# Transformer block with gated linear recurrence, Fourier mixing and squared-ReLU MLP

A Trainium2 kernel in Tile, and a series of changes to it. Each change is traced through the code, then its result is given.

The kernel normalises and modulates 1024 latent and 256 context tokens, mixes them with a Fourier branch over the latents and a bidirectional gated recurrence over eight heads, merges both branches, and applies an MLP. Most matrix operands are split into F32R high and low parts and multiplied in three passes that accumulate in PSUM. `Stream` loads and splits weight pages ahead of use, while `Gemvs` computes the remaining modulation vectors a few steps per head. The pools `const`, `wp`, `sm` and `pg` stay open throughout, and `xp`, `lp` and `yp` follow one another in the remaining SBUF. Tile derives the semaphores from tile accesses and releases slots after their last readers, with one early section scheduled by hand.

## The kernel

This version passes the check below.

~~~python
import math
from contextlib import ExitStack, contextmanager
import numpy as np
import concourse.bass as bass
import concourse.tile as tile
from concourse import mybir
from concourse._compat import with_exitstack
from concourse.masks import make_identity
F32 = mybir.dt.float32
F32R = mybir.dt.float32r
BF16 = mybir.dt.bfloat16
I32 = mybir.dt.int32
AF = mybir.ActivationFunctionType
ALU = mybir.AluOpType
P = 128
D = 1024
T = 1024
TC = 256
TL = T + TC
KT = 8
FF = 4096
HB = 512
NK = 258
PAGE = 1032
EPS = 1e-6
PRIO = 600
GC0 = math.sqrt(2.0 / math.pi)
GC1 = GC0 * 0.044715
V_C, V_CC, V_GMIX, V_GMLP, V_CW, V_CB, V_BA, V_BX, V_LAM = 0, 8, 16, 24, 32, 64, 72, 88, 104
V_SH1, V_SC1, V_SH2, V_SC2 = 120, 128, 136, 144
NV = 152
WIN_UY, WIN_UF, WIN_GA, WIN_GB = 8, 16, 20, 28
def f32(ap):
    return ap.bitcast(F32)
@with_exitstack
def block_kernel(es: ExitStack, tc: tile.TileContext, a, out):
    nc = tc.nc
    V, S, PE = nc.vector, nc.scalar, nc.tensor
    dma = nc.sync.dma_start
    const = es.enter_context(tc.tile_pool(name="const", bufs=1))
    wp = es.enter_context(tc.tile_pool(name="wp", bufs=3))
    sm = es.enter_context(tc.tile_pool(name="sm", bufs=4))
    pg = es.enter_context(tc.tile_pool(name="pg", bufs=24))
    psum = es.enter_context(tc.tile_pool(name="psum", bufs=3, space=bass.MemoryType.PSUM))
    dram = es.enter_context(tc.tile_pool(name="dram", bufs=1, space=bass.MemoryType.DRAM))
    uid = [0]
    def nm(s):
        uid[0] += 1
        return f"{s}_{uid[0]}"
    def page(shape, dt=F32, pool=None, tag="s"):
        return (pool or pg).tile(shape, dt, tag=tag, name=nm("pg"))
    def mm_ps():
        return psum.tile([P, 1024], F32, tag="mm", name=nm("mm"))
    def sm_ps():
        return psum.tile([P, HB], F32, tag="sm", name=nm("smp"), bufs=2)
    def wr_tile():
        return wp.tile([P, 1024], F32, tag="wr", name=nm("wr"))
    def tiny(w, dt=F32):
        return sm.tile([P, 32], dt, tag="tiny", name=nm("tiny"), bufs=12)[:, 0:w]
    def split(src, hi, lo):
        return S.activation(hi, src, AF.Copy), V.tensor_tensor(lo, src, f32(hi), ALU.subtract)
    @contextmanager
    def after(*ops):
        with ExitStack() as st:
            for o in ops:
                st.enter_context(tc.issue_after(o.ins))
            yield
    class Stream:
        def __init__(self, items):
            self.items, self.raw, self.done, self.i = items, [], [], 0
        def take(self, prio=PRIO):
            if prio is not None:
                with tc.high_priority(offset=prio):
                    self.ahead()
            w = self.done[self.i]
            self.done[self.i] = None
            self.i += 1
            return w
        def ahead(self, split_to=None, load_to=None):
            while len(self.raw) < min(self.i + 4 if load_to is None else load_to, len(self.items)):
                src, shape = self.items[len(self.raw)]
                r = wr_tile()[:, 0:shape[1] * shape[2]]
                dma(r, src)
                self.raw.append(r)
            while len(self.done) < min(self.i + 3 if split_to is None else split_to, len(self.items)):
                j = len(self.done)
                r, shape = self.raw[j], self.items[j][1]
                h, l = (wp.tile([P, 1024], F32R, tag=t, name=nm(t), bufs=n)[:, 0:shape[1] * shape[2]]
                        for t, n in (("wh", 3), ("wl", 3)))
                if shape[1] == 5:
                    V.tensor_tensor(r[:, 256:512], r[:, 0:256], r[:, 256:512], ALU.add)
                    V.scalar_tensor_tensor(r[:, 0:256], r[:, 0:256], 2.0, r[:, 256:512], ALU.mult, ALU.subtract)
                split(r, h, l)
                self.done.append([t.rearrange("p (a b) -> p a b", b=shape[2]) for t in (h, l)])
    W8 = (P, KT, P)
    order = [(a["win"][WIN_UF + g], W8) for g in range(4)]
    order += [(a["win"][WIN_GA + m], W8) for m in range(KT - 1)]
    order += [(a["win"][0], W8), (a["win"][WIN_GA + KT - 1], W8)]
    for h in range(KT):
        order.append((a["wg"][h], (P, 4, P)))
        if h + 1 < KT:
            order.append((a["win"][h + 1], W8))
        order += [(a["win"][WIN_UY + h], W8), (a["wf"][h], (P, 5, P)), (a["win"][WIN_GB + h], W8)]
    order += [(a["wlo"][m], W8) for m in range(KT)]
    order += [(a["w1"][f], W8) for f in range(FF // P)]
    weights = Stream(order)
    def passes(w, x):
        return ((w[0], x[0]), (w[0], x[1]), (w[1], x[0]))
    ident = const.tile([P, P], F32, name="ident")
    make_identity(nc, ident)
    ones = const.tile([P, P], F32, name="ones")
    V.memset(ones, 1.0)
    eps = const.tile([P, 1], F32, name="eps")
    V.memset(eps, EPS)
    pv = const.tile([P, NV], F32, name="pv")
    half = const.tile([P, 48], F32, name="half")
    def col(i, t=pv):
        return t[:, i:i + 1]
    def prep_vectors():
        for r0, n in ((0, 120), (120, 32)):
            raw = wp.tile([P, 1024], F32, tag="wr", name=nm("wr"))[:, 0:P]
            dma(raw[0:n], a["vecs"][r0:r0 + n])
            ps = sm_ps()
            PE.transpose(ps[:, 0:n], raw[0:n], ident[0:n, 0:n])
            V.tensor_copy(pv[:, r0:r0 + n], ps[:, 0:n])
        t = tiny(16)
        S.activation(t, pv[:, 0:16], AF.Tanh, scale=0.5)
        V.scalar_tensor_tensor(t, t, 1.0, pv[:, 0:16], ALU.add, ALU.mult)
        V.tensor_scalar(silu, t, 0.5, None, ALU.mult)
        V.tensor_scalar(half[:, 0:32], pv[:, V_BA:V_BA + 32], 0.5, None, ALU.mult)
        t2 = tiny(16)
        V.tensor_scalar(t2[:, 0:8], pv[:, V_SC1:V_SC1 + 8], 1.0, None, ALU.add)
        V.tensor_tensor(gb[:, 0:8], t2[:, 0:8], pv[:, V_GMIX:V_GMIX + 8], ALU.mult)
        V.tensor_scalar(t2[:, 8:16], pv[:, V_SC2:V_SC2 + 8], 1.0, None, ALU.add)
        V.tensor_tensor(gb[:, 8:16], t2[:, 8:16], pv[:, V_GMLP:V_GMLP + 8], ALU.mult)
    silu = const.tile([P, 16], F32, name="silu")
    gb = const.tile([P, 16], F32, name="gb")
    lneg = const.tile([P, 16], F32, name="lneg")
    lhalf = const.tile([P, 16], F32, name="lhalf")
    def prep_lam():
        lam = pv[:, V_LAM:V_LAM + 16]
        ab, z, d, s2, acc = tiny(16), tiny(16), tiny(16), tiny(16), tiny(16)
        V.scalar_tensor_tensor(ab, lam, -1.0, lam, ALU.mult, ALU.max)
        S.activation(z, ab, AF.Exp, scale=-1.0)
        V.tensor_scalar(d, z, 2.0, None, ALU.add)
        V.reciprocal(d, d)
        V.tensor_tensor(z, z, d, ALU.mult)
        V.tensor_tensor(s2, z, z, ALU.mult)
        V.tensor_scalar(acc, s2, 1.0 / 17, 1.0 / 15, ALU.mult, ALU.add)
        for k in (13, 11, 9, 7, 5, 3, 1):
            V.tensor_tensor(acc, acc, s2, ALU.mult)
            V.tensor_scalar(acc, acc, 1.0 / k, None, ALU.add)
        V.tensor_tensor(acc, acc, z, ALU.mult)
        V.tensor_scalar(d, lam, -1.0, 0.0, ALU.mult, ALU.max)
        V.scalar_tensor_tensor(acc, acc, 2.0, d, ALU.mult, ALU.add)
        V.tensor_scalar(lneg, acc, -4.0, None, ALU.mult)
        V.tensor_scalar(lhalf, acc, -2.0, None, ALU.mult)
    def rstd(ss):
        r = tiny(ss.shape[1])
        S.activation(r, ss, AF.Sqrt, scale=1.0 / D, bias=eps)
        V.reciprocal(r, r)
        return r
    def square_sum(src, dst):
        j = sm.tile([P, 1024], BF16, tag="jk", name=nm("jk"), bufs=2)
        S.activation(j[:, 0:src.shape[1]], src, AF.Square, accum_out=dst)
    ga_d = dram.tile([KT, P, T], F32, name="ga_d")
    z_d = dram.tile([KT, P, T], F32, name="z_d")
    gt_d = dram.tile([2, D], F32, name="gt_d")
    gyb_d = dram.tile([KT, P, T], F32, name="gyb_d")
    mod = const.tile([P, 64], F32, name="mod")
    M_SH1, M_GS1, M_SHC, M_GSC, M_SH2, M_GS2 = 0, 8, 16, 24, 32, 40
    def gemv_load(kp, new):
        wm = [new([P, 2, 4 * P]) for _ in range(4)]
        for i in range(4):
            dma(wm[i], a["wm0"][kp, :, 2 * i:2 * i + 2, :])
        return wm
    def gemv_acc(wm, which, acc=None, ks=range(KT)):
        if acc is None:
            acc = sm.tile([P, 4 * P], F32, tag="acc", name=nm("acc"), bufs=2)
        for k in ks:
            sc = col(8 * which + k, silu)
            w = wm[k // 2][:, k % 2, :]
            if k == 0:
                V.tensor_scalar(acc, w, sc, None, ALU.mult)
            else:
                V.scalar_tensor_tensor(acc, w, sc, acc, ALU.mult, ALU.add)
        return acc
    def gemv_cols(kp, which, acc, ps=None):
        ps = sm_ps() if ps is None else ps
        for j in range(4):
            PE.matmul(ps[:, j:j + 1], acc[:, P * j:P * (j + 1)], ones[:, 0:1], start=True, stop=True)
        b, kt = (M_SH1, M_SHC)[which] + 2 * kp, 2 * kp
        d = mod[:, b + 8:b + 10]
        V.tensor_tensor(mod[:, b:b + 2], ps[:, 0:4:2], pv[:, V_SH1 + kt:V_SH1 + kt + 2], ALU.add)
        V.tensor_tensor(d, ps[:, 1:4:2], pv[:, V_GMIX + kt:V_GMIX + kt + 2], ALU.mult)
        V.tensor_tensor(d, d, gb[:, kt:kt + 2], ALU.add)
    class Gemvs:
        def __init__(self):
            self.order, self.k, self.acc = [1, 2, 0, 3], 0, None
        def steps(self, n, last=None):
            if self.k == KT:
                self.reduce()
            with after(*([last] if last else [])):
                for k in range(self.k, self.k + n):
                    if k == 0:
                        self.acc = wr_tile()
                    w = wr_tile()
                    dma(w, a["wm1"][k, :, self.order[0] * D:(self.order[0] + 1) * D])
                    if k == 0:
                        V.tensor_scalar(self.acc, w, col(k, silu), None, ALU.mult)
                    else:
                        V.scalar_tensor_tensor(self.acc, w, col(k, silu), self.acc, ALU.mult, ALU.add)
                    self.k = k + 1
        def reduce(self):
            c0 = self.order.pop(0)
            self.k = 0
            if c0 in (0, 3):
                self.rows(c0 // 3)
            else:
                self.cols(c0)
        def rows(self, i):
            br = wr_tile()
            dma(br, a["brow"][i].partition_broadcast(P))
            for h in range(2):
                s = slice(h * HB, (h + 1) * HB)
                ps = sm_ps()
                PE.matmul(ps, ones, self.acc[:, s], start=True, stop=True)
                V.tensor_tensor(br[:, s], br[:, s], ps, ALU.add)
            dma(gt_d[i:i + 1], br[0:1])
        def cols(self, c0):
            ps = sm_ps()
            for k in range(KT):
                PE.matmul(ps[:, k:k + 1], self.acc[:, k * P:(k + 1) * P], ones[:, 0:1], start=True, stop=True)
            if c0 == 1:
                V.tensor_tensor(mod[:, M_SH2:M_SH2 + 8], ps[:, 0:8], pv[:, V_SH2:V_SH2 + 8], ALU.add)
            else:
                d = mod[:, M_GS2:M_GS2 + 8]
                V.tensor_tensor(d, ps[:, 0:8], pv[:, V_GMLP:V_GMLP + 8], ALU.mult)
                V.tensor_tensor(d, d, gb[:, 8:16], ALU.add)
    gv = Gemvs()
    hT = [[page([P, T], F32R) for _ in range(2)] for _ in range(KT)]
    hC, ab = [], []
    a64 = const.tile([P, 2, 2, NK], F32R, tag="gt", name="a64")
    def lat_mm(ps, w, k):
        for i, (l, r) in enumerate(passes(w, hT[k])):
            for h in range(2):
                PE.matmul(ps[:, h * HB:(h + 1) * HB], l[:, k, :], r[:, h * HB:(h + 1) * HB],
                          start=k == 0 and i == 0, stop=k == KT - 1 and i == 2)
    def mm_lat(prio=PRIO):
        w = weights.take(prio)
        ps = mm_ps()
        for k in range(KT):
            lat_mm(ps, w, k)
        return ps
    with tc.tile_pool(name="xp", bufs=17, reuse_waits="tile") as xp:
        def xpage(shape, dt=F32):
            return page(shape, dt, xp, "x")
        er, ersel, ec2 = xpage([16, HB]), xpage([16, T]), xpage([P, HB])
        prep_vectors()
        for t, n in ((er, "er"), (ersel, "sel"), (ec2, "ec2")):
            dma(t, a[n])
        ers, selr = xpage([16, 2, HB], F32R), xpage([16, T], F32R)
        V.tensor_copy(selr, ersel)
        split(er, ers[:, 0], ers[:, 1])
        xs, ss, pos = [], tiny(8), []
        for i in range(KT):
            xs.append(xpage([P, D]))
            dma(xs[i], a["x"][i * P:(i + 1) * P])
        wm = [gemv_load(0, page)]
        weights.ahead(0, 3)
        wm.append(gemv_load(1, page))
        for i in range(KT):
            if i < 6:
                if i % 2 == 0:
                    ps = mm_ps()
                pos.append(ps[:, (i % 2) * HB:(i % 2 + 1) * HB])
            else:
                pos.append(sm_ps())
            for j in range(2):
                PE.matmul(pos[i], selr[:, i * P:(i + 1) * P], ers[:, j], start=j == 0, stop=j == 1)
        rs = []
        def add_pos(i):
            V.tensor_tensor(xs[i][:, 0:HB], xs[i][:, 0:HB], pos[i], ALU.add)
            V.tensor_tensor(xs[i][:, HB:D], xs[i][:, HB:D], ec2, ALU.add)
            square_sum(xs[i], ss[:, i:i + 1])
            rs.append(tiny(1))
            S.activation(rs[i], ss[:, i:i + 1], AF.Sqrt, scale=1.0 / D, bias=eps)
        def normalise(i):
            V.reciprocal(rs[i], rs[i])
            if i % 2 == 0 or i == KT - 1:
                S.activation(xs[i], xs[i], AF.Copy, scale=rs[i])
            else:
                V.tensor_scalar(xs[i], xs[i], rs[i], None, ALU.mult)
        def transposed(kt):
            pss = [sm_ps() for _ in range(2)]
            for h in range(2):
                for i in range(4):
                    PE.transpose(pss[h][:, i * P:(i + 1) * P], xs[4 * h + i][:, kt * P:(kt + 1) * P], ident)
            return pss
        def modulate(kt, pss, between=None):
            hf = xpage([P, T])
            for h in range(2):
                s = slice(h * HB, (h + 1) * HB)
                S.activation(hf[:, s], pss[h], AF.Identity, scale=col(M_GS1 + kt, mod), bias=col(M_SH1 + kt, mod))
                if between:
                    split(hf[:, s], *(t[:, s] for t in hT[kt]))
                    between(h)
            if not between:
                split(hf, *hT[kt])
        with tc.manual_schedule(engines={mybir.EngineType.PE, mybir.EngineType.DVE, mybir.EngineType.Activation}):
            S.activation(tiny(1), eps, AF.Sqrt)
            for i in range(KT):
                add_pos(i)
                if i > 1:
                    normalise(i - 2)
            acc = gemv_acc(wm[0], 0, None, range(2))
            normalise(KT - 2)
            gemv_acc(wm[0], 0, acc, range(2, 5))
            normalise(KT - 1)
            gemv_acc(wm[0], 0, acc, range(5, 8))
            pt = transposed(0)
            weights.ahead(1, 3)
            weights.ahead(2, 3)
            gemv_cols(0, 0, acc, mm_ps())
            acc = gemv_acc(wm[1], 0, None, (0, 1))
            modulate(0, pt, lambda h: gemv_acc(wm[1], 0, acc, (2,)) if h == 0 else None)
            pt = transposed(1)
            weights.ahead(3, 3)
            gemv_acc(wm[1], 0, acc, range(3, 6))
            modulate(1, pt)
            gemv_acc(wm[1], 0, acc, range(6, 8))
            wuf = list(weights.done)
            psf = [mm_ps() for _ in range(3)]
            def uf_mm(kt, gs=range(3)):
                for g in gs:
                    lat_mm(psf[g], wuf[g], kt)
            uf_mm(0)
            uf_mm(1, (0, 1))
            for kt in range(2, KT):
                if kt % 2 == 0:
                    gemv_cols(kt // 2, 0, acc)
                    if kt < 6:
                        wm.append(gemv_load(kt // 2 + 1, page))
                        acc = gemv_acc(wm[kt // 2 + 1], 0, None, range(4))
                pt = transposed(kt)
                if kt == 2:
                    uf_mm(1, (2,))
                modulate(kt, pt)
                if kt % 2 == 0 and kt < 6:
                    gemv_acc(wm[kt // 2 + 1], 0, acc, range(4, 8))
                if kt == KT - 1:
                    for _ in range(3):
                        weights.take(0)
                if kt > 2:
                    uf_mm(kt - 1)
            uf_mm(KT - 1)
        def merge_gate(m, new=xpage):
            ps = mm_lat()
            g = new([P, T])
            S.activation(g, ps, AF.Tanh, scale=0.5)
            dma(ga_d[m], g)
        dcs = sm.tile([P, 130], F32, tag="dcs", name="dcs", bufs=1)
        dma(dcs, a["dcs"])
        dch = sm.tile([P, 130], F32R, tag="dch", name="dch", bufs=1)
        dcl = sm.tile([P, 130], F32R, tag="dcl", name="dcl", bufs=1)
        split(dcs, dch, dcl)
        tab = []
        def load_tab(i):
            r = page([P, 2, 2, NK], F32, xp, "x")
            dma(r, a["tab"][i])
            h, l = page([P, 2, 2, NK], F32R, xp, "x"), page([P, 2, 2, NK], F32R, xp, "x")
            split(r, h, l)
            tab.append((h, l, r))
        e256 = sm.tile([P, 2, 2], F32, tag="e256", name="e256", bufs=1)
        pq = [[page([P, 4, 256], F32R, xp, "x") for _ in range(2)] for _ in range(2)]
        p64 = sm.tile([P, 4, 4], F32, tag="p64", name="p64", bufs=1)
        def fourier_in(psu):
            u = xpage([P, T])
            S.activation(u, psu, AF.Copy)
            return u
        def fold(g, u):
            e, o, f = (page([P, T], F32, xp, "x") for _ in range(3))
            V.tensor_tensor(e[:, 1:512], u[:, 1:512], u[:, 1023:512:-1], ALU.add)
            V.tensor_copy(e[:, 0:1], u[:, 0:1])
            V.tensor_copy(e[:, 512:513], u[:, 512:513])
            V.tensor_tensor(o[:, 1:512], u[:, 1:512], u[:, 1023:512:-1], ALU.subtract)
            V.tensor_tensor(f[:, 0:256], e[:, 0:256], e[:, 512:256:-1], ALU.add)
            V.tensor_tensor(f[:, 256:512], e[:, 0:256], e[:, 512:256:-1], ALU.subtract)
            V.memset(f[:, 512:513], 0.0)
            V.tensor_tensor(f[:, 513:768], o[:, 1:256], o[:, 511:256:-1], ALU.subtract)
            V.tensor_tensor(f[:, 768:1023], o[:, 1:256], o[:, 511:256:-1], ALU.add)
            V.tensor_copy(f[:, 1023:1024], o[:, 256:257])
            V.tensor_copy(e256[:, g // 2, g % 2:g % 2 + 1], e[:, 256:257])
            fh, fl = page([P, T], F32R, xp, "x"), page([P, T], F32R, xp, "x")
            split(f, fh, fl)
            return fh, fl
        def channels(g, fh, fl):
            ps = mm_ps()
            for q in range(8):
                n0, n1 = (0, 66) if q < 4 else (66, 130)
                o0 = 66 * q if q < 4 else HB + 64 * (q - 4)
                for i, (l, r) in enumerate(passes((fh, fl), (dch, dcl))):
                    PE.matmul(ps[:, o0:o0 + n1 - n0], l[:, q * P:(q + 1) * P], r[:, n0:n1],
                              start=i == 0, stop=i == 2)
            for s, (o0, n) in enumerate(((0, 66), (HB, 64))):
                src = ps[:, o0:o0 + 4 * n].rearrange("p (q j) -> p q j", j=n)
                hi, lo = (t[:, :, 64 * g:64 * g + 64] for t in pq[s])
                S.activation(hi, src[:, :, 0:64], AF.Copy)
                V.tensor_tensor(lo, src[:, :, 0:64], f32(hi), ALU.subtract)
                if s == 0:
                    V.tensor_copy(p64[:, :, g:g + 1], src[:, :, 64:65])
        def load_ctx():
            sc_ = tiny(2)
            for i in range(2):
                xt = xpage([P, D])
                dma(xt, a["ctx"][i * P:(i + 1) * P])
                square_sum(xt, sc_[:, i:i + 1])
                xcn.append(xt)
            r = rstd(sc_)
            for i in range(2):
                S.activation(xcn[i], xcn[i], AF.Copy, scale=r[:, i:i + 1])
        def ctx_in(kt):
            ps = sm_ps()
            for i in range(2):
                PE.transpose(ps[:, i * P:(i + 1) * P], xcn[i][:, kt * P:(kt + 1) * P], ident)
            hf = sm.tile([P, TC], F32, tag="jk", name=nm("hfc"), bufs=2)
            S.activation(hf, ps[:, 0:TC], AF.Identity, scale=col(M_GSC + kt, mod), bias=col(M_SHC + kt, mod))
            split(hf, hC[kt // 4][0][:, kt % 4, :], hC[kt // 4][1][:, kt % 4, :])
        xcn = []
        us = [fourier_in(p) for p in psf]
        us.append(fourier_in(mm_lat()))
        load_ctx()
        hC += [[page([P, 4, TC], F32R) for _ in range(2)] for _ in range(2)]
        for g in range(4):
            f = fold(g, us[g])
            merge_gate(g)
            channels(g, *f)
        for i in range(2):
            load_tab(i)
        alt = xpage([P, NK])
        dma(alt, a["alt"].partition_broadcast(P))
        for kt in range(0, KT, 2):
            gemv_cols(kt // 2, 1, gemv_acc(gemv_load(kt // 2, page), 1))
            for k in (kt, kt + 1):
                ctx_in(k)
            if kt < 6:
                merge_gate(4 + kt // 2)
        ab += [page([P, 2, 2, NK], F32R) for _ in range(4)]
        pse = sm_ps()
        for g2 in range(2):
            PE.matmul(pse[64 * g2:64 * g2 + 64, 0:2], dcs[:, 0:64], e256[:, :, g2], start=True, stop=True)
        PE.matmul(pse[0:4, 2:3], e256.rearrange("p a b -> p (a b)"), dcs[:, 64:65], start=True, stop=True)
        es256 = sm.tile([P, 3], F32, tag="es256", name="es256", bufs=1)
        V.tensor_copy(es256[:, 0:2], pse[:, 0:2])
        V.tensor_copy(es256[0:4, 2:3], pse[0:4, 2:3])
        ps = mm_ps()
        for par in range(2):
            for q in range(2):
                PE.matmul(ps[0:4, par * HB:par * HB + NK], p64[:, 2 * par + q, :], tab[0][2][:, par, q, :],
                          start=q == 0, stop=q == 1)
        af = xpage([P, 2, NK])
        V.memset(af, 0.0)
        V.scalar_tensor_tensor(af[0:4, 0, :], alt[0:4], es256[0:4, 2:3], ps[0:4, 0:NK], ALU.mult, ALU.add)
        V.tensor_copy(af[0:4, 1, :], ps[0:4, HB:HB + NK])
        split(af, a64[:, 0], a64[:, 1])
        for s in range(2):
            for ct in range(2):
                ps = mm_ps()
                for par in range(2):
                    n = 0
                    for q in range(2):
                        w = [t[:, 2 * par + q, ct * P:(ct + 1) * P] for t in pq[s]]
                        x = [t[:, par, q, :] for t in tab[s][0:2]]
                        for l, r in passes(w, x):
                            PE.matmul(ps[:, par * HB:par * HB + NK], l, r, start=n == 0, stop=n == 5)
                            n += 1
                af = page([P, 2, NK], F32, xp, "x")
                if s == 0:
                    V.scalar_tensor_tensor(af[:, 0, :], alt, es256[:, ct:ct + 1], ps[:, 0:NK], ALU.mult, ALU.add)
                else:
                    S.activation(af[:, 0, :], ps[:, 0:NK], AF.Copy)
                S.activation(af[:, 1, :], ps[:, HB:HB + NK], AF.Copy)
                t = ab[2 * s + ct]
                split(af, t[:, 0], t[:, 1])
    prep_lam()
    with tc.tile_pool(name="lp", bufs=14, reuse_waits="tile") as lp:
        def lt(dt=F32, n=TL):
            return lp.tile([P, TL], dt, tag="l", name=nm("l"))[:, 0:n]
        def conv(hd):
            w = weights.take()
            ps, pc = mm_ps(), sm_ps()
            for k in range(KT):
                lat_mm(ps, w, k)
                for i, (l, r) in enumerate(passes(w, hC[k // 4])):
                    PE.matmul(pc[:, 0:TC], l[:, k, :], r[:, k % 4, :],
                              start=k == 0 and i == 0, stop=k == KT - 1 and i == 2)
            with tc.high_priority(offset=150):
                return conv_out(hd, ps, pc)
        def conv_out(hd, ps, pc):
            xc = lt()
            for src, o0, n in ((ps, 0, T), (pc, T, TC)):
                dst = xc[:, o0:o0 + n]
                S.activation(dst, src[:, 0:n], AF.Identity, scale=col(V_CW + 16 + hd), bias=col(V_CB + hd))
                for k, d0, d1, s0 in ((0, 2, n, 0), (1, 1, n, 0), (3, 0, n - 1, 1)):
                    V.scalar_tensor_tensor(dst[:, d0:d1], src[:, s0:s0 + d1 - d0], col(V_CW + 8 * k + hd),
                                           dst[:, d0:d1], ALU.mult, ALU.add)
            xh, xl = lt(F32R), lt(F32R)
            split(xc, xh, xl)
            return xc, xh, xl
        def gates(hd, xc, xh, xl):
            w = weights.take()
            tt = []
            for j in range(4):
                wj = [t[:, j, :] for t in w]
                ps, pc = mm_ps(), sm_ps()
                for i, (l, r) in enumerate(passes(wj, (xh, xl))):
                    for h in range(2):
                        PE.matmul(ps[:, h * HB:(h + 1) * HB], l, r[:, h * HB:(h + 1) * HB], start=i == 0, stop=i == 2)
                    PE.matmul(pc[:, 0:TC], l, r[:, T:TL], start=i == 0, stop=i == 2)
                d, kind = j // 2, j % 2
                t = lt()
                b = col(16 * kind + 8 * d + hd, half)
                S.activation(t[:, 0:T], ps, AF.Tanh, scale=0.5, bias=b)
                S.activation(t[:, T:TL], pc[:, 0:TC], AF.Tanh, scale=0.5, bias=b)
                tt.append(t)
            hs, st = [], []
            for d in range(2):
                tr, ti = tt[2 * d], tt[2 * d + 1]
                q = lt()
                i = 8 * d + hd
                S.activation(q, tr, AF.Tanh, scale=col(i, lhalf), bias=col(i, lhalf))
                S.activation(tr, tr, AF.Exp, scale=col(i, lneg), bias=col(i, lneg))
                V.scalar_tensor_tensor(q, tr, 1.0, q, ALU.add, ALU.mult)
                S.activation(tr, q, AF.Copy, bias=1.0)
                V.scalar_tensor_tensor(q, q, 2.0, q, ALU.add, ALU.mult)
                V.scalar_tensor_tensor(ti, ti, 1.0, xc, ALU.add, ALU.mult)
                st.append((tr, ti, q))
            for d in range(2):
                q = st[d][2]
                S.activation(q, q, AF.Sqrt, scale=-0.25)
            for d in range(2):
                tr, ti, q = st[d]
                V.tensor_tensor(ti, ti, q, ALU.mult)
                if d == 0:
                    V.tensor_tensor_scan(q[:, T:TL], tr[:, T:TL], ti[:, T:TL], 0.0, ALU.mult, ALU.add)
                    V.tensor_tensor_scan(q[:, 0:T], tr[:, 0:T], ti[:, 0:T], q[:, TL - 1:TL], ALU.mult, ALU.add)
                else:
                    rv = lambda t, lo, hi: t[:, lo:hi][:, ::-1]
                    V.tensor_tensor_scan(rv(q, T, TL), rv(tr, T, TL), rv(ti, T, TL), 0.0, ALU.mult, ALU.add)
                    V.tensor_tensor_scan(rv(q, 0, T), rv(tr, 0, T), rv(ti, 0, T), q[:, T:T + 1], ALU.mult, ALU.add)
                hs.append(q)
            y = hs[0][:, 0:T]
            return y, V.tensor_tensor(y, y, hs[1][:, 0:T], ALU.add)
        def gelu_out(hd, y):
            ps = mm_lat(PRIO if hd + 1 < KT else None)
            t = lt(n=T)
            S.activation(t, ps, AF.Square, scale=math.sqrt(GC1))
            V.scalar_tensor_tensor(t, t, GC0, ps, ALU.add, ALU.mult)
            S.activation(t, t, AF.Tanh)
            V.scalar_tensor_tensor(t, t, 1.0, ps, ALU.add, ALU.mult)
            V.scalar_tensor_tensor(t, t, 0.5, y, ALU.mult, ALU.mult)
            if hd + 1 < KT:
                dma(z_d[hd], t)
            return t
        def fourier_out(m):
            prio = PRIO if m + 1 < KT else None
            if prio is None:
                with tc.high_priority(offset=PRIO):
                    weights.ahead(weights.i + 2)
            w5 = weights.take(prio)
            uv = []
            for s in range(2):
                ps = mm_ps()
                for par in range(2):
                    o = ps[:, par * HB:par * HB + NK]
                    n = 0
                    for ct in range(2):
                        t = ab[2 * s + ct]
                        w = [x[:, 2 * (1 - s) + ct, :] for x in w5]
                        for l, r in passes(w, (t[:, 0, par, :], t[:, 1, par, :])):
                            PE.matmul(o, l, r, start=n == 0, stop=s == 1 and n == 5)
                            n += 1
                    if s == 0:
                        w = [x[:, 4, :] for x in w5]
                        for i, (l, r) in enumerate(passes(w, (a64[:, 0, par, :], a64[:, 1, par, :]))):
                            PE.matmul(o, l, r, start=False, stop=i == 2)
                uv.append(ps)
            U, W = uv
            yb = lt(n=T)
            lo, hi = (slice(0, 513, 2), slice(1, 512, 2)), (slice(1022, 513, -2), slice(1023, 512, -2))
            ulo, uhi = (slice(0, 257), slice(HB, HB + 256)), (slice(1, 256), slice(HB, HB + 256))
            for p in range(2):
              with tc.high_priority(offset=150):
                S.activation(yb[:, lo[p]], U[:, ulo[p]], AF.Copy)
                S.activation(yb[:, hi[p]], U[:, uhi[p]], AF.Copy)
            for p in range(2):
              with tc.high_priority(offset=150):
                V.tensor_tensor(yb[:, lo[p]], yb[:, lo[p]], W[:, ulo[p]], ALU.subtract)
                V.tensor_tensor(yb[:, hi[p]], yb[:, hi[p]], W[:, uhi[p]], ALU.add)
            ps = mm_lat(prio)
            if prio is None:
                weights.ahead()
            g = lt(n=T)
            S.activation(g, ps, AF.Tanh, scale=0.5)
            V.scalar_tensor_tensor(yb, g, 1.0, yb, ALU.add, ALU.mult)
            dma(gyb_d[m], yb)
        def load_z(k):
            hi, lo = page([P, T], F32R), page([P, T], F32R)
            r = wr_tile()
            dma(r, z_d[k])
            split(r, hi, lo)
            return hi, lo
        z = []
        cur = conv(0)
        merge_gate(KT - 1, lambda shape: lt(n=T))
        for hd in range(KT):
            y, last = gates(hd, *cur)
            if hd + 1 < KT:
                cur = conv(hd + 1)
            else:
                z += [load_z(k) for k in range(2)]
            t = gelu_out(hd, y)
            gv.steps(4, last)
            fourier_out(hd)
        z += [load_z(k) for k in range(2, 4)]
        hi, lo = page([P, T], F32R), page([P, T], F32R)
        split(t, hi, lo)
        zlast = (hi, lo)
    with tc.tile_pool(name="yp", bufs=17, reuse_waits="tile") as yp:
        def ypage(shape, dt=F32):
            return page(shape, dt, yp, "y")
        z += [load_z(k) for k in range(4, KT - 1)]
        z.append(zlast)
        gv.steps(0)
        gt = const.tile([P, D], F32, tag="gt", name="gt1")
        dma(gt, gt_d[0].partition_broadcast(P))
        def load_split(src, hi, lo, gate=None):
            r = wr_tile()[:, 0:src.shape[1]]
            dma(r, src)
            if gate is not None:
                V.tensor_tensor(r, r, gate, ALU.mult)
            split(r, hi, lo)
        def load_wo(dh, k):
            s = slice(dh * HB, (dh + 1) * HB)
            t = (page if dh else ypage)([P, 2, HB], F32R)
            load_split(a["w_out"][k * P:(k + 1) * P, s], t[:, 0], t[:, 1])
            return t
        merged, wo = [], [[], []]
        def merge_mm(ps, w, k0, k1):
            for k in range(k0, k1):
                for i, (l, r) in enumerate(passes(w, z[k])):
                    for h in range(2):
                        PE.matmul(ps[:, h * HB:(h + 1) * HB], l[:, k, :], r[:, h * HB:(h + 1) * HB],
                                  start=k == 0 and i == 0, stop=k == KT - 1 and i == 2)
        def merge_out(m, ps):
            gm, gy = (wp.tile([P, T], F32, tag="wr", name=nm("wr")) for _ in range(2))
            dma(gm, ga_d[m])
            dma(gy, gyb_d[m])
            V.scalar_tensor_tensor(gm, gm, 1.0, ps, ALU.add, ALU.mult)
            V.tensor_tensor(gy, gy, gm, ALU.add)
            pool = page if m < 4 else ypage
            hi, lo = pool([P, T], F32R), pool([P, T], F32R)
            S.activation(hi, gy, AF.Copy, scale=0.5)
            V.scalar_tensor_tensor(lo, gy, 0.5, f32(hi), ALU.mult, ALU.subtract)
            merged.append((hi, lo))
        pss, ws = [mm_ps() for _ in range(2)], [weights.take() for _ in range(2)]
        for k0, k1 in ((0, 4), (4, 8)):
            for ps, w in zip(pss, ws):
                merge_mm(ps, w, k0, k1)
        for m in range(KT):
            if m >= 2:
                pss.append(mm_ps())
                merge_mm(pss[m], weights.take(), 0, KT)
            merge_out(m, pss[m])
            if m >= 4:
                wo[0] += [load_wo(0, 2 * (m - 4) + k) for k in range(2)]
        x2 = [page([P, D]) for _ in range(KT)]
        h2 = [[None] * KT for _ in range(2)]
        ss2 = tiny(8)
        xn = [None] * KT
        def norm_tile(i):
            square_sum(x2[i], ss2[:, i:i + 1])
            r = rstd(ss2[:, i:i + 1])
            xn[i] = ypage([P, D])
            V.tensor_scalar(xn[i], x2[i], r, None, ALU.mult)
        def norm_half(h):
            for kt in range(KT):
                ps = sm_ps()
                for i in range(4):
                    PE.transpose(ps[:, i * P:(i + 1) * P], xn[4 * h + i][:, kt * P:(kt + 1) * P], ident)
                hf = sm.tile([P, HB], F32, tag="jk", name=nm("hf"), bufs=2)
                if kt % 2:
                    V.tensor_scalar(hf, ps, col(M_GS2 + kt, mod), col(M_SH2 + kt, mod), ALU.mult, ALU.add)
                else:
                    S.activation(hf, ps, AF.Identity, scale=col(M_GS2 + kt, mod), bias=col(M_SH2 + kt, mod))
                t = (page if h else ypage)([P, 2, HB], F32R)
                split(hf, t[:, 0], t[:, 1])
                h2[h][kt] = t
        def out_mm(ps, dh, i, k0, k1):
            for k in range(k0, k1):
                m = [t[:, i * P:(i + 1) * P] for t in merged[k]]
                for j, (l, r) in enumerate(passes(m, (wo[dh][k][:, 0], wo[dh][k][:, 1]))):
                    PE.matmul(ps, l, r, start=k == 0 and j == 0, stop=k == KT - 1 and j == 2)
        for i in range(KT):
            dma(x2[i], a["x"][i * P:(i + 1) * P])
        for dh in range(2):
            s = slice(dh * HB, (dh + 1) * HB)
            pss = []
            def out_ps():
                t = mm_ps()
                pss.extend([t[:, 0:HB], t[:, HB:2 * HB]])
            if dh == 0:
                out_ps()
                for k0, k1 in ((0, 7), (7, 8)):
                    for i in range(2):
                        out_mm(pss[i], dh, i, k0, k1)
            for i in range(KT):
                if i >= len(pss):
                    out_ps()
                if dh or i >= 2:
                    out_mm(pss[i], dh, i, 0, KT)
                g = sm.tile([P, HB], F32, tag="jk", name=nm("g"), bufs=2)
                if dh == 0:
                    pos = page([P, D])
                    dma(pos, a["pos"][i * P:(i + 1) * P])
                    V.tensor_tensor(x2[i], x2[i], pos, ALU.add)
                    if i >= 2:
                        wo[1].append(load_wo(1, i - 2))
                    if i == KT - 1:
                        wo[1] += [load_wo(1, k) for k in (6, 7)]
                with tc.high_priority(offset=150 if dh else 0):
                    V.tensor_tensor(g, pss[i], gt[:, s], ALU.mult)
                    V.tensor_tensor(x2[i][:, s], x2[i][:, s], g, ALU.add)
                if dh == 1:
                    norm_tile(i)
                    if i == 3:
                        norm_half(0)
        norm_half(1)
        gt2 = const.tile([P, D], F32, tag="gt", name="gt2")
        dma(gt2, gt_d[1].partition_broadcast(P))
        def ff1(ps, w, h):
            for k in range(KT):
                for i, (l, r) in enumerate(passes(w, (h2[h][k][:, 0], h2[h][k][:, 1]))):
                    PE.matmul(ps[:, h * HB:(h + 1) * HB], l[:, k, :], r,
                              start=k == 0 and i == 0, stop=k == KT - 1 and i == 2)
        def act(ps):
            r = ypage([P, T])
            S.activation(r, ps, AF.Relu)
            hi, lo = ypage([P, T], F32R), ypage([P, T], F32R)
            S.activation(hi, r, AF.Square)
            V.tensor_tensor(r, r, r, ALU.mult)
            V.tensor_tensor(lo, r, f32(hi), ALU.subtract)
            return hi, lo
        def load_w2(f):
            hi, lo = page([P, D], F32R), page([P, D], F32R)
            load_split(a["w2"][f * P:(f + 1) * P], hi, lo, gt2)
            return hi, lo
        def ff2(ps, i, f0, f1, hs=(0, 1)):
            for f in range(f0, f1):
                l2 = [t[:, i * P:(i + 1) * P] for t in av[f]]
                for j, (l, r) in enumerate(passes(l2, wv[f])):
                    for h in hs:
                        PE.matmul(ps[:, h * HB:(h + 1) * HB], l, r[:, h * HB:(h + 1) * HB],
                                  start=f == 0 and j == 0, stop=f == CH - 1 and j == 2)
        def finish(i):
            square_sum(x2[i], ssf[:, i:i + 1])
            r = rstd(ssf[:, i:i + 1])
            V.scalar_tensor_tensor(x2[i], x2[i], r, gfin, ALU.mult, ALU.mult)
            dma(out[i * P:(i + 1) * P], x2[i])
        CH = 4
        NC = FF // P // CH
        ssf = tiny(8)
        for c in range(NC):
            av, wv = [], []
            if c == 0:
                ws, pss = [weights.take() for _ in range(3)], [mm_ps() for _ in range(3)]
                for h in range(2):
                    for w, ps in zip(ws, pss):
                        ff1(ps, w, h)
                for j, ps in enumerate(pss):
                    av.append(act(ps))
                    wv.append(load_w2(j))
            for f in range(len(av), CH):
                w, ps = weights.take(), mm_ps()
                for h in range(2):
                    ff1(ps, w, h)
                av.append(act(ps))
                wv.append(load_w2(c * CH + f))
            pss = [mm_ps() for _ in range(2)]
            for f0, f1 in ((0, CH - 1), (CH - 1, CH)):
                for i in range(2):
                    ff2(pss[i], i, f0, f1)
            if c == NC - 1:
                gfin = wp.tile([P, D], F32, tag="wr", name="gfin")
                dma(gfin, a["g_final"].partition_broadcast(P))
            for i in range(KT):
                if i >= 2:
                    pss.append(mm_ps())
                    for hs in ((0,), (1,)) if c == NC - 1 and i == KT - 1 else ((0, 1),):
                        ff2(pss[i], i, 0, CH, hs)
                if c < NC - 1 or i < KT - 1:
                    V.tensor_tensor(x2[i], x2[i], pss[i], ALU.add)
                if c == NC - 1 and i:
                    finish(i - 1)
        i = KT - 1
        hs = (slice(0, HB), slice(HB, D))
        xg = wp.tile([P, 1024], F32, tag="wr", name=nm("wr"))
        st = tiny(2)
        for h, s in enumerate(hs):
            V.tensor_tensor(x2[i][:, s], x2[i][:, s], pss[i][:, s], ALU.add)
            square_sum(x2[i][:, s], st[:, h:h + 1])
            V.tensor_tensor(xg[:, s], x2[i][:, s], gfin[:, s], ALU.mult)
        V.tensor_tensor(ssf[:, i:i + 1], st[:, 0:1], st[:, 1:2], ALU.add)
        r = rstd(ssf[:, i:i + 1])
        V.tensor_scalar(xg[:, hs[0]], xg[:, hs[0]], r, None, ALU.mult)
        S.activation(xg[:, hs[1]], xg[:, hs[1]], AF.Copy, scale=r)
        for s in hs:
            dma(out[i * P:(i + 1) * P, s], xg[:, s])
def _sincos(pos, dim):
    half = dim // 2
    freqs = np.exp(np.float32(-math.log(10000.0)) * np.arange(half, dtype=np.float32) / np.float32(half))
    ang = pos.astype(np.float32)[:, None] * freqs[None, :].astype(np.float32)
    return np.concatenate([np.sin(ang), np.cos(ang)], axis=-1).astype(np.float32)
def _tables():
    c = {}
    c["er"] = _sincos(np.arange(16), 512)
    ec = _sincos(np.arange(64), 512)
    c["pos"] = np.concatenate([np.repeat(c["er"], 64, 0), np.tile(ec, (16, 1))], 1)
    c["ec2"] = np.concatenate([ec, ec], 0)
    sel = np.zeros((16, T), np.float32)
    sel[np.arange(T) // 64, np.arange(T)] = 1.0
    c["sel"] = sel
    ch = np.arange(128)[:, None]
    dcs = np.zeros((128, 130))
    dcs[:, 0:65] = np.cos(2 * np.pi * ((ch * np.arange(65)[None]) % 128) / 128)
    dcs[:, 66:130] = np.sin(2 * np.pi * ((ch * np.arange(64)[None]) % 128) / 128)
    c["dcs"] = dcs.astype(np.float32)
    norm = 1.0 / math.sqrt(T * 128)
    t0 = np.arange(256)[:, None]
    ke, ko = np.arange(257)[None], np.arange(256)[None]
    tab = np.zeros((4, 256, NK))
    tab[0, :, 0:257] = np.cos(2 * np.pi * ((t0 * ke) % 512) / 512)
    tab[1, :, 0:256] = np.cos(2 * np.pi * ((t0 * (2 * ko + 1)) % 1024) / 1024)
    tab[2, :, 0:257] = np.sin(2 * np.pi * ((t0 * ke) % 512) / 512)
    tab[3, :, 0:256] = np.sin(2 * np.pi * (((t0 + 1) * (2 * ko + 1)) % 1024) / 1024)
    tab = (tab * norm).astype(np.float32).reshape(2, 2, 2, 128, NK)
    c["tab"] = np.ascontiguousarray(tab.transpose(0, 3, 1, 2, 4))
    alt = np.zeros(NK)
    alt[0:257] = norm * (1 - 2 * (np.arange(257) % 2))
    c["alt"] = alt.astype(np.float32)
    return c
def _pages(w):
    k, n = w.shape
    return w.reshape(k // P, P, n // P, P).transpose(2, 1, 0, 3)
def _arrays(i):
    r = {k: np.asarray(v) for k, v in i.items()}
    d = {"x": r["x"][0], "ctx": r["ctx"][0], "w_out": r["w_out"][0], "w2": r["w2"][0], "g_final": r["g_final"]}
    bm = r["b_mod"][0].reshape(6, KT, P)
    rows = lambda v: np.asarray(v).reshape(-1, P)
    d["vecs"] = np.concatenate([
        rows(r["c"]), rows(r["c_ctx"]), rows(r["g_mix"]), rows(r["g_mlp"]), rows(r["conv_w"]), rows(r["conv_b"]),
        rows(r["b_a"]), rows(r["b_x"]), rows(r["lam"]), bm[0], bm[1], bm[3], bm[4]], 0)
    d["win"] = _pages(r["w_in"][0])
    d["wlo"] = _pages(r["w_lru_out"][0])
    d["w1"] = _pages(r["w1"][0])
    wa, wx = r["w_a"][0], r["w_x"][0]
    d["wg"] = np.stack([wa[0], wx[0], wa[1], wx[1]], 0).transpose(1, 2, 0, 3)
    wm = r["w_mod"][0]
    w0 = wm[:, 0:2 * D].reshape(KT, P, 2, KT // 2, 2, P)
    d["wm0"] = w0.transpose(3, 1, 0, 4, 2, 5).reshape(KT // 2, P, KT, 4 * P)
    d["wm1"] = wm[:, 2 * D:].reshape(KT, P, 4 * D)
    d["brow"] = np.stack([bm[2].reshape(D), bm[5].reshape(D)], 0)
    wf = r["w_f_out"][0].reshape(4, P, D)
    wl = wf[:, 0:64]
    wr = np.concatenate([np.zeros_like(wf[:, 0:1]), wf[:, :64:-1]], 1)
    m = np.zeros((KT, P, 5, P), wf.dtype)
    for s, w in enumerate((wl, wr)):
        w = w.reshape(2, P, KT, P)
        m[:, :, 2 * s:2 * s + 2, :] = w.transpose(2, 1, 0, 3)
    m[:, 0:4, 4, :] = wf[:, 64].reshape(4, KT, P).transpose(1, 0, 2)
    d["wf"] = m
    d.update(_tables())
    return {k: np.ascontiguousarray(v) for k, v in d.items()}
def kernel(**inputs):
    import concourse.bacc as bacc
    from concourse.bass_utils import run_bass_kernel_spmd
    nc = bacc.Bacc("TRN2", target_bir_lowering=False, num_devices=1, dynamic_dma_scratch_size=2048)
    arrays = _arrays(inputs)
    feed, aps = {}, {}
    for n, v in arrays.items():
        feed[f"in_{n}"] = v
        aps[n] = nc.dram_tensor(f"in_{n}", v.shape, mybir.dt.from_np(v.dtype), kind="ExternalInput").ap()
    out = nc.dram_tensor("out", (T, D), F32, kind="ExternalOutput").ap()
    with tile.TileContext(nc) as tc:
        block_kernel(tc, aps, out)
    res = run_bass_kernel_spmd(nc, [feed], core_ids=[0])
    return np.asarray(res.results[0]["out"]).reshape(1, T, D)
~~~

## The check

Each version is built for the chip and then run in the instruction-level simulator with its race detector on. The run must end, and the outputs must be finite and agree with the reference within bounds. A version can fail by a data race (a PSUM bank conflict among them), a semaphore race, a deadlock, NaN or inf, wrong values, a read of memory that it has not written, or a refusal by the build. The simulator fills memory that was never written with NaN and refuses most reads of bytes that still belong to an earlier tile. Tile gives a tile its slot at its first write; tiles of one tag take their slots in the order in which the code first writes them, while other ready work may be reordered; a deadlock over slots is found when the kernel is built.

## Change 1, to the kernel above

~~~diff
--- before.py
+++ after.py
@@ -38,7 +38,7 @@
     V, S, PE = nc.vector, nc.scalar, nc.tensor
     dma = nc.sync.dma_start
     const = es.enter_context(tc.tile_pool(name="const", bufs=1))
-    wp = es.enter_context(tc.tile_pool(name="wp", bufs=3))
+    wp = es.enter_context(tc.tile_pool(name="wp", bufs=4))
     sm = es.enter_context(tc.tile_pool(name="sm", bufs=4))
     pg = es.enter_context(tc.tile_pool(name="pg", bufs=24))
     psum = es.enter_context(tc.tile_pool(name="psum", bufs=3, space=bass.MemoryType.PSUM))
@@ -108,7 +108,7 @@
         return ((w[0], x[0]), (w[0], x[1]), (w[1], x[0]))
     ident = const.tile([P, P], F32, name="ident")
     make_identity(nc, ident)
-    ones = const.tile([P, P], F32, name="ones")
+    ones = const.tile([P, 1], F32, name="ones")
     V.memset(ones, 1.0)
     eps = const.tile([P, 1], F32, name="eps")
     V.memset(eps, EPS)
@@ -169,6 +169,7 @@
     gyb_d = dram.tile([KT, P, T], F32, name="gyb_d")
     mod = const.tile([P, 64], F32, name="mod")
     M_SH1, M_GS1, M_SHC, M_GSC, M_SH2, M_GS2 = 0, 8, 16, 24, 32, 40
+    gacc, nacc = const.tile([P, D], F32, name="gacc"), [0]
     def gemv_load(kp, new):
         wm = [new([P, 2, 4 * P]) for _ in range(4)]
         for i in range(4):
@@ -176,7 +177,8 @@
         return wm
     def gemv_acc(wm, which, acc=None, ks=range(KT)):
         if acc is None:
-            acc = sm.tile([P, 4 * P], F32, tag="acc", name=nm("acc"), bufs=2)
+            acc = gacc[:, 4 * P * (nacc[0] % 2):4 * P * (nacc[0] % 2 + 1)]
+            nacc[0] += 1
         for k in ks:
             sc = col(8 * which + k, silu)
             w = wm[k // 2][:, k % 2, :]
@@ -188,7 +190,7 @@
     def gemv_cols(kp, which, acc, ps=None):
         ps = sm_ps() if ps is None else ps
         for j in range(4):
-            PE.matmul(ps[:, j:j + 1], acc[:, P * j:P * (j + 1)], ones[:, 0:1], start=True, stop=True)
+            PE.matmul(ps[:, j:j + 1], acc[:, P * j:P * (j + 1)], ones, start=True, stop=True)
         b, kt = (M_SH1, M_SHC)[which] + 2 * kp, 2 * kp
         d = mod[:, b + 8:b + 10]
         V.tensor_tensor(mod[:, b:b + 2], ps[:, 0:4:2], pv[:, V_SH1 + kt:V_SH1 + kt + 2], ALU.add)
@@ -196,14 +198,12 @@
         V.tensor_tensor(d, d, gb[:, kt:kt + 2], ALU.add)
     class Gemvs:
         def __init__(self):
-            self.order, self.k, self.acc = [1, 2, 0, 3], 0, None
+            self.order, self.k, self.acc = [1, 2, 0, 3], 0, gacc
         def steps(self, n, last=None):
             if self.k == KT:
                 self.reduce()
             with after(*([last] if last else [])):
                 for k in range(self.k, self.k + n):
-                    if k == 0:
-                        self.acc = wr_tile()
                     w = wr_tile()
                     dma(w, a["wm1"][k, :, self.order[0] * D:(self.order[0] + 1) * D])
                     if k == 0:
@@ -224,13 +224,13 @@
             for h in range(2):
                 s = slice(h * HB, (h + 1) * HB)
                 ps = sm_ps()
-                PE.matmul(ps, ones, self.acc[:, s], start=True, stop=True)
-                V.tensor_tensor(br[:, s], br[:, s], ps, ALU.add)
+                PE.matmul(ps[0:1], ones, self.acc[:, s], start=True, stop=True)
+                V.tensor_tensor(br[0:1, s], br[0:1, s], ps[0:1], ALU.add)
             dma(gt_d[i:i + 1], br[0:1])
         def cols(self, c0):
             ps = sm_ps()
             for k in range(KT):
-                PE.matmul(ps[:, k:k + 1], self.acc[:, k * P:(k + 1) * P], ones[:, 0:1], start=True, stop=True)
+                PE.matmul(ps[:, k:k + 1], self.acc[:, k * P:(k + 1) * P], ones, start=True, stop=True)
             if c0 == 1:
                 V.tensor_tensor(mod[:, M_SH2:M_SH2 + 8], ps[:, 0:8], pv[:, V_SH2:V_SH2 + 8], ALU.add)
             else:
@@ -252,7 +252,7 @@
         for k in range(KT):
             lat_mm(ps, w, k)
         return ps
-    with tc.tile_pool(name="xp", bufs=17, reuse_waits="tile") as xp:
+    with tc.tile_pool(name="xp", bufs=16, reuse_waits="tile") as xp:
         def xpage(shape, dt=F32):
             return page(shape, dt, xp, "x")
         er, ersel, ec2 = xpage([16, HB]), xpage([16, T]), xpage([P, HB])
@@ -485,7 +485,7 @@
     prep_lam()
     with tc.tile_pool(name="lp", bufs=14, reuse_waits="tile") as lp:
         def lt(dt=F32, n=TL):
-            return lp.tile([P, TL], dt, tag="l", name=nm("l"))[:, 0:n]
+            return lp.tile([P, n], dt, tag="l" if n == TL else "t", name=nm("l"), bufs=11 if n == TL else 3)
         def conv(hd):
             w = weights.take()
             ps, pc = mm_ps(), sm_ps()
~~~

The change moves the GEMV accumulators into a constant tile `gacc`, narrows `ones` to one column, computes `rows` on one partition, gives `wp` a fourth buffer, trims `xp`, and splits the `lp` tiles into tags "l" and "t". Two things are to be checked: whether all pools open together fit in an SBUF partition, and whether 11 "l" and 3 "t" slots cover the tiles live at once.

Each tag takes its buffer count times its largest tile, padded to 32 bytes. Per partition `const` holds 10,112 bytes: 4,128 for tag "gt", 4,096 for `gacc`, 32 for `ones`, 1,856 for the rest. `wp` takes (4 + 3 + 3) × 4,096, `sm` without "acc" 7,392, `pg` 24 × 4,128, in all 157,536. Of the three pools that follow one another, `xp` needs 66,048, `lp` 11 × 5,120 + 3 × 4,096 = 68,608, and `yp` 69,632. The largest sum is 227,168. The Trainium skill's page "SBUF — State Buffer" gives 224 KiB; less `dynamic_dma_scratch_size=2048` that is 227,328, so all fit.

A head writes `xc`, `xh`, `xl`, four `tt` tiles and two `q`, and `conv(hd + 1)` adds three. `xh` and `xl` end with the gate matmuls that feed `tt`, so 10 tiles share 11 "l" slots. The last head's `t`, `yb` and `g` fill 3 "t" slots; earlier heads release `t` through `dma(z_d[hd], t)`. In `xp`, `us`, `xcn`, one `fold` with its gate page and `pq` make 4 + 2 + 6 + 4 = 16. In the code `gemv_cols` and `reduce` read `gacc` before each rewrite of what they read, and Tile keeps that order.

Verdict: it passes the check.

Result: the version passed the check.

## Change 2, on top of change 1

~~~diff
--- before.py
+++ after.py
@@ -108,7 +108,7 @@
         return ((w[0], x[0]), (w[0], x[1]), (w[1], x[0]))
     ident = const.tile([P, P], F32, name="ident")
     make_identity(nc, ident)
-    ones = const.tile([P, 1], F32, name="ones")
+    ones = const.tile([P, P], F32, name="ones")
     V.memset(ones, 1.0)
     eps = const.tile([P, 1], F32, name="eps")
     V.memset(eps, EPS)
@@ -190,7 +190,7 @@
     def gemv_cols(kp, which, acc, ps=None):
         ps = sm_ps() if ps is None else ps
         for j in range(4):
-            PE.matmul(ps[:, j:j + 1], acc[:, P * j:P * (j + 1)], ones, start=True, stop=True)
+            PE.matmul(ps[:, j:j + 1], acc[:, P * j:P * (j + 1)], ones[:, 0:1], start=True, stop=True)
         b, kt = (M_SH1, M_SHC)[which] + 2 * kp, 2 * kp
         d = mod[:, b + 8:b + 10]
         V.tensor_tensor(mod[:, b:b + 2], ps[:, 0:4:2], pv[:, V_SH1 + kt:V_SH1 + kt + 2], ALU.add)
@@ -224,13 +224,13 @@
             for h in range(2):
                 s = slice(h * HB, (h + 1) * HB)
                 ps = sm_ps()
-                PE.matmul(ps[0:1], ones, self.acc[:, s], start=True, stop=True)
-                V.tensor_tensor(br[0:1, s], br[0:1, s], ps[0:1], ALU.add)
+                PE.matmul(ps, ones, self.acc[:, s], start=True, stop=True)
+                V.tensor_tensor(br[:, s], br[:, s], ps, ALU.add)
             dma(gt_d[i:i + 1], br[0:1])
         def cols(self, c0):
             ps = sm_ps()
             for k in range(KT):
-                PE.matmul(ps[:, k:k + 1], self.acc[:, k * P:(k + 1) * P], ones, start=True, stop=True)
+                PE.matmul(ps[:, k:k + 1], self.acc[:, k * P:(k + 1) * P], ones[:, 0:1], start=True, stop=True)
             if c0 == 1:
                 V.tensor_tensor(mod[:, M_SH2:M_SH2 + 8], ps[:, 0:8], pv[:, V_SH2:V_SH2 + 8], ALU.add)
             else:
@@ -485,7 +485,7 @@
     prep_lam()
     with tc.tile_pool(name="lp", bufs=14, reuse_waits="tile") as lp:
         def lt(dt=F32, n=TL):
-            return lp.tile([P, n], dt, tag="l" if n == TL else "t", name=nm("l"), bufs=11 if n == TL else 3)
+            return lp.tile([P, n], dt, tag="l" if n == TL else "t", name=nm("l"), bufs=12 if n == TL else 2)
         def conv(hd):
             w = weights.take()
             ps, pc = mm_ps(), sm_ps()
@@ -626,7 +626,7 @@
         hi, lo = page([P, T], F32R), page([P, T], F32R)
         split(t, hi, lo)
         zlast = (hi, lo)
-    with tc.tile_pool(name="yp", bufs=17, reuse_waits="tile") as yp:
+    with tc.tile_pool(name="yp", bufs=16, reuse_waits="tile") as yp:
         def ypage(shape, dt=F32):
             return page(shape, dt, yp, "y")
         z += [load_z(k) for k in range(4, KT - 1)]
~~~

The change restores the 128-column `ones` and the full-partition arithmetic in `rows`, sets the `lp` tags to 12 "l" and 2 "t" slots, and reduces `yp` to 16 buffers. Two things are to be checked: whether `const`, `wp`, `sm` and `pg` together with the largest of `xp`, `lp` and `yp` fit in an SBUF partition, and whether two "t" slots can serve `t`, `yb` and `g`.

With 128 columns `ones` takes 512 bytes per partition, and `const` comes to 10,592, with 4,096 for `gacc` and 4,128 for tag "gt". `wp` takes (4 + 3 + 3) × 4,096 = 40,960, `sm` 7,392 and `pg` 24 × 4,128 = 99,072. These stay open and sum to 158,016. A partition has 224 KiB, less `dynamic_dma_scratch_size=2048`: 227,328 bytes, so at most 69,312 remain.

`xp` needs 16 × 4,128 = 66,048 and `yp` 16 × 4,096 = 65,536; both fit. `lp` holds 12 "l" tiles of 1,280 floats and 2 "t" tiles of 1,024: 12 × 5,120 + 2 × 4,096 = 69,632. The sum 227,648 exceeds the partition by at least 320 bytes.

On the "t" slots, heads 0 to 6 end `t` with `dma(z_d[hd], t)`. In the last head `g` needs the slot of `t`, whose reader `split(t, hi, lo)` uses only "s" pages and does not wait for `g`. Two slots would serve, but `lp` has no room beside the open pools and the build refuses it.

Verdict: the build refuses it.

Result: the version was refused by the build.

~~~text
ValueError: Not enough space for pool "lp" with 68 kb per partition, max_allocated=0 in MemoryType.SB. There was 67.53125 kb per partition left
  Pool allocated at kernel.py:486
  line 895, in kernel: block_kernel(tc, aps, out)
~~~

## Change 3, on top of change 1

~~~diff
--- before.py
+++ after.py
@@ -220,7 +220,7 @@
                 self.cols(c0)
         def rows(self, i):
             br = wr_tile()
-            dma(br, a["brow"][i].partition_broadcast(P))
+            dma(br[0:1], a["brow"][i:i + 1])
             for h in range(2):
                 s = slice(h * HB, (h + 1) * HB)
                 ps = sm_ps()
~~~

The change loads the bias row in `rows` into partition 0 of `br` alone, where it was broadcast to all 128 partitions before. Two things are to be checked: whether every later read of `br`, in the adds and in the store to `gt_d`, stays within `br[0:1]`, and whether the source `a["brow"][i:i + 1]` matches the shape and contents that row needs.

`rows` takes `br` from `wr_tile()`, and the load now writes only `br[0:1]`. In the version it starts from, the matmul writes `ps[0:1]`, since `ones` has one column. The add `V.tensor_tensor(br[0:1, s], br[0:1, s], ps[0:1], ALU.add)` covers columns 0 to 511 and 512 to 1023 of partition 0. The store `dma(gt_d[i:i + 1], br[0:1])` reads that same partition. Partitions 1 to 127 of `br` stay unwritten, and no line reads them, so neither NaN nor bytes of an earlier tile are touched. Tile orders load, adds and store through `br`.

`d["brow"]` stacks `bm[2].reshape(D)` and `bm[5].reshape(D)`, so its shape is (2, 1024). The slice `a["brow"][i:i + 1]` is one row of 1024 floats, the shape of `br[0:1]`. `reduce` passes `c0 // 3`, which is 0 for `c0 == 0` and 1 for `c0 == 3`. `wm1` starts at column `2 * D`, so these are chunks 2 and 5 of the modulation, the chunks whose biases the two rows hold. Each sum receives its own bias.

Verdict: it passes the check.

Result: the version passed the check.

## Change 4, on top of change 3

~~~diff
--- before.py
+++ after.py
@@ -485,7 +485,7 @@
     prep_lam()
     with tc.tile_pool(name="lp", bufs=14, reuse_waits="tile") as lp:
         def lt(dt=F32, n=TL):
-            return lp.tile([P, n], dt, tag="l" if n == TL else "t", name=nm("l"), bufs=11 if n == TL else 3)
+            return lp.tile([P, n], dt, tag="l" if n == TL else "t", name=nm("l"), bufs=12 if n == TL else 2)
         def conv(hd):
             w = weights.take()
             ps, pc = mm_ps(), sm_ps()
~~~

The change gives the `lp` tag "l" 12 slots in place of 11 and the tag "t" 2 slots in place of 3. Two things are to be checked: whether the last head's `t`, read by `split` after the loop, can give up its slot when `fourier_out` needs both `yb` and `g`, and whether the resized `lp` fits in SBUF beside the pools that stay open.

In heads 0 to 6 `t` ends with `dma(z_d[hd], t)` and `yb` with `dma(gyb_d[m], yb)`, so two "t" slots turn over on earlier lines alone. In the last head `t` and `yb` hold both slots. `g` cannot take the slot of `yb`, which is multiplied by `g`, so it waits for `split(t, hi, lo)`. That split writes "s" pages, after the four pages of `load_z(2)` and `load_z(3)`. The 24 "s" slots hold 16 `hT`, 4 `ab` and the 4 pages of `z[0]` and `z[1]`. The six pages come from `ab` and `hT`, whose last readers are the matmuls of `fourier_out(7)`. These need "mm" slots, freed by the reads in `gates` and `gelu_out`, and not `g`. Tile may issue the ready split first, and `g` follows.

For the fit, `const` takes 10,112 bytes, `wp` 40,960, `sm` 7,392 and `pg` 99,072, in all 157,536. `lp` takes 12 × 5,120 + 2 × 4,096 = 69,632, which gives 227,168. A partition has 224 KiB less `dynamic_dma_scratch_size=2048`, 227,328, so `lp` fits.

Verdict: it passes the check.

Result: the version passed the check.

## Change 5, to the kernel above

~~~diff
--- before.py
+++ after.py
@@ -38,7 +38,7 @@
     V, S, PE = nc.vector, nc.scalar, nc.tensor
     dma = nc.sync.dma_start
     const = es.enter_context(tc.tile_pool(name="const", bufs=1))
-    wp = es.enter_context(tc.tile_pool(name="wp", bufs=3))
+    wp = es.enter_context(tc.tile_pool(name="wp", bufs=4))
     sm = es.enter_context(tc.tile_pool(name="sm", bufs=4))
     pg = es.enter_context(tc.tile_pool(name="pg", bufs=24))
     psum = es.enter_context(tc.tile_pool(name="psum", bufs=3, space=bass.MemoryType.PSUM))
@@ -169,6 +169,7 @@
     gyb_d = dram.tile([KT, P, T], F32, name="gyb_d")
     mod = const.tile([P, 64], F32, name="mod")
     M_SH1, M_GS1, M_SHC, M_GSC, M_SH2, M_GS2 = 0, 8, 16, 24, 32, 40
+    gacc, nacc = const.tile([P, D], F32, name="gacc"), [0]
     def gemv_load(kp, new):
         wm = [new([P, 2, 4 * P]) for _ in range(4)]
         for i in range(4):
@@ -176,7 +177,8 @@
         return wm
     def gemv_acc(wm, which, acc=None, ks=range(KT)):
         if acc is None:
-            acc = sm.tile([P, 4 * P], F32, tag="acc", name=nm("acc"), bufs=2)
+            acc = gacc[:, 4 * P * (nacc[0] % 2):4 * P * (nacc[0] % 2 + 1)]
+            nacc[0] += 1
         for k in ks:
             sc = col(8 * which + k, silu)
             w = wm[k // 2][:, k % 2, :]
@@ -196,14 +198,12 @@
         V.tensor_tensor(d, d, gb[:, kt:kt + 2], ALU.add)
     class Gemvs:
         def __init__(self):
-            self.order, self.k, self.acc = [1, 2, 0, 3], 0, None
+            self.order, self.k, self.acc = [1, 2, 0, 3], 0, gacc
         def steps(self, n, last=None):
             if self.k == KT:
                 self.reduce()
             with after(*([last] if last else [])):
                 for k in range(self.k, self.k + n):
-                    if k == 0:
-                        self.acc = wr_tile()
                     w = wr_tile()
                     dma(w, a["wm1"][k, :, self.order[0] * D:(self.order[0] + 1) * D])
                     if k == 0:
@@ -485,7 +485,7 @@
     prep_lam()
     with tc.tile_pool(name="lp", bufs=14, reuse_waits="tile") as lp:
         def lt(dt=F32, n=TL):
-            return lp.tile([P, TL], dt, tag="l", name=nm("l"))[:, 0:n]
+            return lp.tile([P, n], dt, tag="l" if n == TL else "t", name=nm("l"), bufs=11 if n == TL else 3)
         def conv(hd):
             w = weights.take()
             ps, pc = mm_ps(), sm_ps()
@@ -626,7 +626,7 @@
         hi, lo = page([P, T], F32R), page([P, T], F32R)
         split(t, hi, lo)
         zlast = (hi, lo)
-    with tc.tile_pool(name="yp", bufs=17, reuse_waits="tile") as yp:
+    with tc.tile_pool(name="yp", bufs=16, reuse_waits="tile") as yp:
         def ypage(shape, dt=F32):
             return page(shape, dt, yp, "y")
         z += [load_z(k) for k in range(4, KT - 1)]
~~~

The change moves the GEMV accumulators into a constant tile `gacc`, gives `wp` a fourth buffer, splits the `lp` tiles into tags "l" and "t", and reduces `yp` to 16 buffers. Two things are to be checked: whether `const`, `wp`, `sm` and `pg` with the largest of `xp`, `lp` and `yp` fit in an SBUF partition, and whether each reader of `gacc` finishes before its next rewrite.

`const` now holds `gacc` with 4,096 bytes per partition beside tag "gt" with 4,128 and 2,368 for the rest, `ones` still 512 among them: 10,592. `wp` grows to (4 + 3 + 3) × 4,096 = 40,960, `sm` without "acc" takes 7,392, and `pg` 24 × 4,128 = 99,072. The sum is 158,016. A partition has 224 KiB less `dynamic_dma_scratch_size=2048`, 227,328, which leaves at most 69,312.

`lp` needs 11 × 5,120 + 3 × 4,096 = 68,608 and `yp` 16 × 4,096 = 65,536, so both fit. `xp` keeps `bufs=17`, and its largest tile is `[P, 2, 2, NK]`, 4,128 bytes: 17 × 4,128 = 70,176. That is at least 864 bytes too many.

On `gacc`, each half is read by `gemv_cols` before the second next `gemv_acc` rewrites it. `steps` calls `self.reduce()`, whose matmuls read the whole tile, before the loop writes `k == 0` again. Tile keeps these writes behind the reads. The accumulators hold, but `xp`, the first of the three pools, has no room and the build refuses it.

Verdict: the build refuses it.

Result: the version was refused by the build.

~~~text
ValueError: Not enough space for pool "xp" with 68.53125 kb per partition, max_allocated=0 in MemoryType.SB. There was 67.53125 kb per partition left
  Pool allocated at kernel.py:255
  line 895, in kernel: block_kernel(tc, aps, out)
~~~

## Change 6, on top of change 3

~~~diff
--- before.py
+++ after.py
@@ -230,7 +230,7 @@
         def cols(self, c0):
             ps = sm_ps()
             for k in range(KT):
-                PE.matmul(ps[:, k:k + 1], self.acc[:, k * P:(k + 1) * P], ones, start=True, stop=True)
+                PE.matmul(ps[:, k:k + 1], self.acc[:, k * P:(k + 1) * P], ones[:, 0:1], start=True, stop=True)
             if c0 == 1:
                 V.tensor_tensor(mod[:, M_SH2:M_SH2 + 8], ps[:, 0:8], pv[:, V_SH2:V_SH2 + 8], ALU.add)
             else:
@@ -485,7 +485,7 @@
     prep_lam()
     with tc.tile_pool(name="lp", bufs=14, reuse_waits="tile") as lp:
         def lt(dt=F32, n=TL):
-            return lp.tile([P, n], dt, tag="l" if n == TL else "t", name=nm("l"), bufs=11 if n == TL else 3)
+            return lp.tile([P, n], dt, tag="l" if n == TL else "t", name=nm("l"), bufs=12 if n == TL else 2)
         def conv(hd):
             w = weights.take()
             ps, pc = mm_ps(), sm_ps()
~~~

The change writes the moving operand in `cols` as `ones[:, 0:1]` and sets the `lp` tags to 12 "l" slots and 2 "t" slots. Two things are to be checked: whether two "t" slots suffice for `t`, `yb` and `g` in the last head, where `t` is read after the loop, and whether the slice of `ones` matches the output `ps[:, k:k + 1]`.

`t` of heads 0 to 6 is finished by `dma(z_d[hd], t)`, so `g` can follow it in one of two "t" slots. Head 7 skips that store: `t` is read by `split(t, hi, lo)` after the loop, `yb` holds the second slot, and `g` waits for that split. The split's pages have tag "s", behind those of `load_z(2)` and `load_z(3)`, six pages in all. Four `ab` pages and 16 `hT` pages are freed by the matmuls of `fourier_out(7)`, which write PSUM and do not need `g`. The `r` tiles of `load_z` come from "wr", which no reader of `g` holds. So the split is ready while `g` waits, Tile may place it first, and its end gives `g` the slot. The 12 "l" slots cover 9 tiles of one head and 3 of the next `conv`.

`ones` is `[P, 1]`, so `ones[:, 0:1]` is the whole tile, one column for the one column of `ps[:, k:k + 1]`. `lp` takes 69,632 bytes beside 157,536 in the open pools, 227,168 against 224 KiB less 2,048, which is 227,328.

Verdict: it passes the check.

Result: the version passed the check.

## Change 7, on top of change 3

~~~diff
--- before.py
+++ after.py
@@ -190,7 +190,7 @@
     def gemv_cols(kp, which, acc, ps=None):
         ps = sm_ps() if ps is None else ps
         for j in range(4):
-            PE.matmul(ps[:, j:j + 1], acc[:, P * j:P * (j + 1)], ones, start=True, stop=True)
+            PE.matmul(ps[:, j:j + 1], acc[:, P * j:P * (j + 1)], ones[:, 0:1], start=True, stop=True)
         b, kt = (M_SH1, M_SHC)[which] + 2 * kp, 2 * kp
         d = mod[:, b + 8:b + 10]
         V.tensor_tensor(mod[:, b:b + 2], ps[:, 0:4:2], pv[:, V_SH1 + kt:V_SH1 + kt + 2], ALU.add)
@@ -485,7 +485,7 @@
     prep_lam()
     with tc.tile_pool(name="lp", bufs=14, reuse_waits="tile") as lp:
         def lt(dt=F32, n=TL):
-            return lp.tile([P, n], dt, tag="l" if n == TL else "t", name=nm("l"), bufs=11 if n == TL else 3)
+            return lp.tile([P, n], dt, tag="l" if n == TL else "t", name=nm("l"), bufs=12 if n == TL else 2)
         def conv(hd):
             w = weights.take()
             ps, pc = mm_ps(), sm_ps()
~~~

The change writes the moving operand in `gemv_cols` as `ones[:, 0:1]` and moves one `lp` slot from tag "t" to tag "l". Two things are to be checked: whether the resized `lp` fits in SBUF beside `const`, `wp`, `sm` and `pg`, and whether the `split` of the last head's `t` can run without waiting for `g` of `fourier_out` to obtain a "t" slot.

`lp` has 12 "l" slots of 5,120 bytes and 2 "t" slots of 4,096, together 69,632 per partition. `const` takes 10,112 with the one-column `ones` padded to 32, `wp` 40,960, `sm` 7,392 and `pg` 99,072, which make 157,536. The total of 227,168 is below 227,328, that is 224 KiB less `dynamic_dma_scratch_size=2048`. In `gemv_cols` the slice `ones[:, 0:1]` of a `[P, 1]` tile is its only column and matches `ps[:, j:j + 1]`.

The last head's `t` gets its final write from `V.scalar_tensor_tensor(t, t, 0.5, y, ALU.mult, ALU.mult)` in `gelu_out`, before `fourier_out(7)`. `split(t, hi, lo)` needs that value and two "s" pages, which come after four pages for `z[2]` and `z[3]`. `ab` frees 4 pages after the `U` and `W` matmuls and `hT` 16 after the gate matmuls. The gate `ps` finds an "mm" slot once `gelu_out` has read its own. None of this reads `g`, and the tags "s" and "t" set no order between them. The split runs while `g` waits, then frees the slot of `t` for `g`.

Verdict: it passes the check.

Result: the version passed the check.
